# A change to a kernel

A Trainium2 kernel in raw Bass. Each change is traced through the code before it is run; then its result is given, and at the end why.

## The inputs

From the reference program:

~~~python
D_MODEL = 1024
BATCH = 1
SEQ = 256
DEPTH = 2
CHUNK = 64
Q_BLOCK = 128
EPS = 1e-6
A_HEADS = 4
A_QK_DIM = 32
A_V_DIM = 64
B_HEADS = 6
B_DIM = 64
CONV_WIDTH = 4
C_HEADS = 6
C_Q_LORA = 192
C_KV_LORA = 128
C_NOPE = 64
C_ROPE = 32
C_V_DIM = 64
ROPE_THETA = 10000.0
D_MIX = A_HEADS * A_V_DIM + B_HEADS * B_DIM + C_HEADS * C_V_DIM
IN_SIZES = (A_HEADS * A_QK_DIM, A_HEADS * A_QK_DIM, A_HEADS * A_QK_DIM, A_HEADS * A_QK_DIM, A_HEADS * A_V_DIM,
            B_HEADS * B_DIM, B_HEADS * B_DIM, B_HEADS * B_DIM, B_HEADS * B_DIM, B_HEADS, B_HEADS,
            C_Q_LORA, C_KV_LORA, C_ROPE)
IN_WIDTH = sum(IN_SIZES)
D_FF = 3584
N_EXPERTS = 8
TOP_K = 2
EXPERT_BLOCK = 256
kernel_name = "hybrid_hymba_diff_mlstm_mla_moe_block"
~~~

The reference program's inputs, by name, type and shape:

~~~text
x: float32 [1, 256, 1024]
c: float32 [1, 1024]
positions: int32 [1, 256]
w_ada: float32 [2, 2, 1024, 3072]
b_ada: float32 [2, 2, 3072]
g_norm: float32 [2, 4, 1024]
w_in: float32 [2, 1024, 2668]
w_out: float32 [2, 1024, 1024]
lam_q1: float32 [2, 32]
lam_k1: float32 [2, 32]
lam_q2: float32 [2, 32]
lam_k2: float32 [2, 32]
g_diff: float32 [2, 64]
w_conv: float32 [2, 4, 768]
b_conv: float32 [2, 768]
b_igate: float32 [2, 6]
b_fgate: float32 [2, 6]
g_mlstm: float32 [2, 384]
g_q_lat: float32 [2, 192]
g_kv_lat: float32 [2, 128]
w_uq: float32 [2, 192, 576]
w_ukv: float32 [2, 128, 768]
w_gate_d: float32 [1, 1024, 3584]
w_up_d: float32 [1, 1024, 3584]
w_down_d: float32 [1, 3584, 1024]
w_router: float32 [1, 1024, 8]
b_router: float32 [1, 8]
w_gate_e: float32 [1, 8, 1024, 3584]
w_up_e: float32 [1, 8, 1024, 3584]
w_down_e: float32 [1, 8, 3584, 1024]
~~~

## The kernel

This version passes the check below. Parts that the changes do not touch are left out, as marked.

~~~python
from contextlib import ExitStack
import numpy as np
import concourse.bass as bass
from concourse import mybir
F32 = mybir.dt.float32
F32R = mybir.dt.float32r
I32 = mybir.dt.int32
U32 = mybir.dt.uint32
ALU = mybir.AluOpType
ACT = mybir.ActivationFunctionType
AX = mybir.AxisListType
P = 128
T, D, L = 256, 1024, 2
TB = T // P
KD = D // P
CHUNK, EPS = 64, 1e-6
AH, AQ, AV = 4, 32, 64
BH, BD, CW = 6, 64, 4
CH, CQL, CKV, CN, CR, CV = 6, 192, 128, 64, 32, 64
FF, NE = 3584, 8
# ... lines 21 to 27 left out
SLOTS, SW = 7, 256
FT = FF // P
STAGES = FT // 2
EARLY = SLOTS - D // SW
USES = 3 * STAGES
# ... lines 33 to 35 left out
HI = 3
WIDE = 192
SLOTS_E = 2 * SLOTS
C_ID, C_TRI, C_CAUS, C_MU, C_MK, C_IOTA, C_ROT, C_FREQ, C_SEL, C_END = 0, 128, 256, 384, 512, 640, 1152, 1184, 1185, 1193
PAIRS = 2 * T
# ... lines 41 to 62 left out
def weight_uses():
# ... lines 64 to 79 left out
    for s in range(STAGES):
# ... lines 81 to 83 left out
        uses.append(("down", 0, s))
# ... lines 85 to 88 left out
def expert_uses():
    uses = []
    for s in range(STAGES):
        uses += [("gu", s, 0), ("gu", s, 1)]
        if s:
            uses.append(("down", s - 1))
    return uses + [("down", STAGES - 1)]
def pack_weights(inputs):
# ... lines 97 to 101 left out
    for kind, a, b in weight_uses():
# ... lines 103 to 108 left out
        elif kind == "down":
# ... lines 110 to 113 left out
def pack_experts(inputs):
    uses = expert_uses()
    out = np.empty((NE, len(uses), P, KD * SW), np.float32)
    tall = {k: inputs[f"w_{k}_e"][0].reshape(NE, KD, P, STAGES, SW) for k in ("gate", "up")}
    flat = inputs["w_down_e"][0].reshape(NE, STAGES, 2, P, D)
    for i, (kind, s, *half) in enumerate(uses):
        if kind == "down":
            out[:, i].reshape(NE, P, 2, D)[...] = flat[:, s].transpose(0, 2, 1, 3)
        else:
            for g, name in enumerate(("gate", "up")):
                k = slice(half[0] * KD // 2, (half[0] + 1) * KD // 2)
# ... lines 125 to 183 left out
def build(nc, ap, out, ypairs):
# ... lines 185 to 188 left out
    expert_at = {u: i for i, u in enumerate(expert_list)}
    assert len(expert_list) == USES and USES % SLOTS_E == 0
# ... lines 191 to 196 left out
    with ExitStack() as ctx:
        def sb(name, shape, dt=F32):
            return ctx.enter_context(nc.sbuf_tensor(name, shape, dt))
        def ps(name, shape):
            return ctx.enter_context(nc.psum_tensor(name, shape, F32))
        def sem(name):
            return ctx.enter_context(nc.semaphore(name))
# ... lines 204 to 211 left out
        with nc.sbuf_tensor("ring_parts", [P, SLOTS, KD * SW], F32R) as ring_parts:
# ... lines 213 to 216 left out
        with nc.sbuf_tensor("scr_parts", [P, KD * T], F32R) as scr_parts:
            pass
        scr = sb("scr", [P, KD, T])
        with nc.sbuf_tensor("h_parts", [P, 2, KD, T], F32R) as h_parts:
            pass
        tok = sb("tok", [P, TB, D])
        mixT = sb("mixT", [P, KD, T])
        con = sb("con", [P, C_END])
# ... lines 225 to 238 stand in the diff
        lam_in = sb("lam_in", [AQ, 4, L])
        lam_pr = sb("lam_pr", [AQ, 2, L])
        lam_e = sb("lam_e", [P, 2, L])
        lam_v = sb("lam_v", [P, L, 2])
# ... lines 243 to 263 left out
        with nc.sbuf_tensor("parts", [P, ARENA], F32R) as parts:
# ... lines 265 to 319 left out
        h_hi, h_lo = h_parts[:, 0, :, :], h_parts[:, 1, :, :]
# ... lines 321 to 324 left out
        sel = cut_parts("ffn", TB, PAIRS)
        cut("ffn", KD * SW - TB * PAIRS)
        w_hi_e = [scr_parts[:, :], parts[:, 0:KD * SW], cut_parts("ffn", KD * SW)]
        assert len(w_hi_e) == HI
        x_hi, x_lo = ([h_parts[:, i, :, j * P:(j + 1) * P] for j in range(TB)] for i in range(2))
# ... lines 330 to 334 left out
        xs = cut("ffn", KD * PAIRS + PAIRS)
# ... lines 336 to 345 left out
        zero8 = cut("route", NE)
        slot = cut("route", 2 * TB)
        msq = cut("route", TB)
        rstd = cut("route", TB)
# ... lines 350 to 356 stand in the diff
        y2 = tok
        ring_at = top["ffn"]
        ring_e = [ring[:, (n_before + i) % SLOTS, :, :] for i in range(SLOTS)] + [cut("ffn", KD, SW) for _ in range(SLOTS_E - SLOTS)]
        w_lo_e = [ring_parts[:, (n_before + i) % SLOTS, :] for i in range(SLOTS)]
        w_lo_e += [parts[:, ring_at + i * KD * SW:ring_at + (i + 1) * KD * SW] for i in range(SLOTS_E - SLOTS)]
# ... lines 362 to 366 left out
        iota = con[:, C_IOTA:C_IOTA + PAIRS]
# ... lines 368 to 382 left out
        params = [(prow[a:b, i, :], src) for i, rows_ in enumerate((rows1, rows2)) for a, b, src in rows_]
# ... lines 384 to 398 left out
        landed_e = [sem(f"landed_e{i}") for i in range(SLOTS_E)]
# ... lines 400 to 444 left out
        gu_full = sem("gu_full")
        silu_done = sem("silu_done")
        act_ready = sem("act_ready")
# ... lines 448 to 452 left out
        hlo_ready = sem("hlo_ready")
        table_ready = sem("table_ready")
        sel_ready = sem("sel_ready")
        xg_full = sem("xg_full")
# ... lines 457 to 462 stand in the diff
        end_full = sem("end_full")
        y1_scaled = sem("y1_scaled")
        y_summed = sem("y_summed")
        ysq_ready = sem("ysq_ready")
        msq_ready = sem("msq_ready")
        end_rstd = sem("end_rstd")
        conv_hi = sem("conv_hi")
        conv_lo = sem("conv_lo")
        x_split = sem("x_split")
        hi_used = sem("hi_used")
# ... lines 473 to 481 left out
        KINDS = ("gate", "up", "down")
        def dense_use(kind, s):
            return 3 * s + KINDS.index(kind)
        def split_free(d):
            s, kind = divmod(d - SPLITS, 3)
            return (down_done if kind == 2 else gu_full), 2 * s + 2
        def split_after(t):
            s = t // 2 + 1
            if s == STAGES:
                return []
            return [dense_use("down", s)] if t % 2 else [dense_use("gate", s), dense_use("up", s)]
# ... lines 493 to 496 left out
        def experts(eng, name, emit, first_variant=128):
# ... lines 498 to 504 left out
            with nc.body(label("next"), valid_engines=own):
                eng.reg_add(turn, turn, 1)
                eng.br_lt(turn, NE, on_true=label("pick"), on_false=label("done"))
# ... lines 508 to 524 left out
            nc.switch_bb(label("done"))
        def blocks(n):
            return [(j, min(P, n - j * P)) for j in range((n + P - 1) // P)]
        def gate_up_of(m, u):
            w = SW if m > 32 else P
            if m == P:
                return PG[:, u % 2, 0:w], PG[:, u % 2, w:2 * w], slice(0, P), w
            return PG[0:P // 2, u % 2, 0:w], PG[P // 2:P, u % 2, 0:w], slice(P // 2, P), w
# ... lines 533 to 537 left out
        def units(n):
            bl = blocks(n)
            return [(s * len(bl) + j, s, j, m) for s in range(STAGES) for j, m in bl]
# ... lines 541 to 546 left out
        def at_unit(e, n, u):
            return e * FT + (FT + (u + 1) * (2 // len(blocks(n))))
        def at_own(e, n, u):
            return e * FT + (u + 1) * (2 // len(blocks(n)))
        def turns(n):
            bl = [(j, m) for j, m in blocks(n)]
            return [(i, j, m) for i, (j, m) in enumerate(sorted(bl, key=lambda x: x[1]))]
# ... lines 554 to 563 left out
        def _(sp):
# ... lines 565 to 573 left out
            for u, (kind, a, b) in enumerate(uses):
                if u >= SLOTS:
                    sp.wait_ge(*last_reader(*uses[u - SLOTS]))
# ... lines 577 to 582 left out
                src = ap["weights"][0:1, at:at + P * n].rearrange("o (p c) -> p (o c)", p=P)
                if n < KD * SW:
                    src = src.rearrange("p (k c) -> p k c", k=KD)
                at += P * n
                sp.dma_start(slot, src).then_inc(landed[slot_of[u]], 16)
            def expert_use(i, e):
                slot = ring_e[i % SLOTS_E].rearrange("p k c -> p (k c)")
                src = ap["experts"][bass.ds(e * (USES * P) + i * P, P), :]
                sp.dma_start(slot, src).then_inc(landed_e[i % SLOTS_E], 16)
            def last_use(i, e):
                kind, s = expert_list[(i - SLOTS_E) % USES][0:2]
                return down_done if kind == "down" else gu_full, e * FT + ((FT if i >= SLOTS_E else 0) + 2 * s + 2)
            for i in range(EARLY):
                sp.wait_ge(*last_reader(*uses[n_before - SLOTS + i]))
                expert_use(i, 0)
            sp.wait_ge(y_full, 3)
            with sp.Fori(0, NE - 1) as e:
                for i in range(EARLY, USES):
                    sp.wait_ge(*last_use(i, e))
                    expert_use(i, e)
                for i in range(EARLY):
                    sp.wait_ge(*last_use(i, e + 1))
                    expert_use(i, e + 1)
# ... lines 606 to 611 stand in the diff
            sp.wait_ge(out_done, 16 * TB)
        @block.tensor
        def _(pe):
            mm = nc.tensor.matmul
# ... lines 616 to 633 left out
            def stats(kind, n, q):
# ... lines 635 to 645 left out
                for b in range(TB):
                    last = mm(bank[:, b:b + 1], s4[:, b * P:(b + 1) * P], ones[:, 0:1], start=True, stop=True)
# ... lines 648 to 651 left out
                for b in range(TB):
                    last = mm(bank[:, b * P:(b + 1) * P], ones[:, :], diag[:, b, :], start=True, stop=True)
# ... lines 654 to 679 left out
            def split_product(out_, w, x, c, first, last):
                c = slice(c, c + P)
# ... lines 682 to 696 left out
            def down_tile(t):
                d = dense_use("down", t // 2)
                pe.wait_ge(split_lo, d + 1)
                for k in range(KD):
                    last = split_product(Yk[:, k, :], d % SPLITS, (act_hi[:, t % 2, :], act_lo[:, t % 2, :]),
                                         t % 2 * D + k * P, t == 0 and k % 2 == 0, t == FT - 1)
                return last
            def mixer(l):
# ... lines 705 to 726 left out
                def a_unit(h, b):
# ... lines 728 to 730 left out
                    r = slice(AQ * h, AQ * (h + 1))
# ... lines 732 to 838 left out
                for i in range(4):
                    bank = take_sc((("rot", i), l))
                    src = qall[CN:CN + CR, 2 * i:2 * i + 2, :].rearrange("p h t -> p (h t)") if i < 3 else zT[CN:CN + CR, :]
                    n = 2 * T if i < 3 else T
                    mm(bank[CN:CN + CR, 0:n], rot, src, start=True, stop=True).then_inc(sc_full, 1)
# ... lines 844 to 888 left out
                for h in range(BH):
# ... lines 890 to 897 left out
                    r = slice(BD * (h % 2), BD * (h % 2) + BD)
# ... lines 899 to 944 left out
                for c in range(D // SW):
                    s = slot("out", c)
                    for j in range(2):
                        for k in range(KD):
                            last = mm(Yk[:, 2 * c + j, :], ring[:, s, k, j * P:(j + 1) * P], mixT[:, k, :],
# ... lines 950 to 974 left out
            for t in range(FT + 1):
                if t < FT:
                    if t >= 2:
                        pe.wait_ge(act_ready, t - 1)
                    gu_tile(t).then_inc(gu_full, 1)
                if t == 3:
                    ada_columns(ADA_DENSE)
                if t >= 1:
                    pe.wait_ge(act_ready, t)
# ... lines 984 to 1005 left out
            for b in range(TB):
                last = mm(bank[:, b * NE:(b + 1) * NE], s4[:, b * P:(b + 1) * P], strip_sum, start=True, stop=True)
# ... lines 1008 to 1020 left out
            for k in range(KD):
                f = slice(k * P, (k + 1) * P)
# ... lines 1023 to 1028 left out
            pe.sem_inc(ye_ready, 2)
            def landed_unit(e, *unit):
                i = expert_at[unit]
                pe.wait_ge(landed_e[i % SLOTS_E], e * (16 * USES // SLOTS_E) + 16 * (i // SLOTS_E + 1))
                return ring_e[i % SLOTS_E].rearrange("p k c -> p (k c)")
            def turn(e, n, u, m):
                pe.wait_ge(act_ready, at_unit(e, n, u))
                if u >= 2:
                    pe.wait_ge(at_ready, at_own(e, n, u - 2))
                r, width = gate_up_of(m, u)[2:]
                for f in range(width // P):
                    last = mm(tr[u % 2][:, f * P:(f + 1) * P], actK[r, u % 2, f * P:(f + 1) * P], ident[r, :],
# ... lines 1041 to 1050 stand in the diff
                        for i in range(P // n):
                            last = mm(bank[i * n:(i + 1) * n, 0:width], xe[:, k, 0:n],
                                      w[k // 4][:, k % 4, i * width:(i + 1) * width], start=(k == 0), stop=(k == KD - 1))
                    last.then_inc(gu_full, 2)
                def down(s):
                    w = landed_unit(e, "down", s).rearrange("p (f c) -> p f c", f=2)
                    pe.wait_ge(at_ready, at_own(e, n, s))
                    if s == 0:
                        pe.wait_ge(ye_ready, e * 2 + 2)
                    for f in range(2):
                        for o, c, width in outputs(0, n):
                            last = mm(o, actT[:, s % 2, f, 0:n], w[:, f, c:c + width],
                                      start=(s == 0 and f == 0), stop=(s == STAGES - 1 and f == 1))
                    last.then_inc(down_done, 2)
                for i in range(STAGES + 2):
                    if i < STAGES:
                        gate_up(i)
                    if 1 <= i <= STAGES:
# ... lines 1069 to 1085 stand in the diff
                        for k in range(KD // 2):
# ... lines 1087 to 1092 stand in the diff
                            last = mm(bank[:, 0:n], lo[:, k, i // 2, i % 2, :], h_parts[:, 0, h * KD // 2 + k, 0:n],
                                      start=False, stop=(h == 1 and k == KD // 2 - 1), skip_group_check=True)
                    if h == 1:
                        last.then_inc(gu_full, 2)
                def down_rest(s):
                    w = landed_unit(e, "down", s).rearrange("p (f c) -> p f c", f=2)
                    pe.wait_ge(act_ready, e * FT + FT + 2 * s + 2)
                    if s == 0:
                        pe.wait_ge(ye_ready, e * 2 + 2)
                    for f in range(2):
                        for o, c, width in outputs(1, n - P):
                            last = mm(o, wide_act[:, f, P:n], w[:, f, c:c + width],
                                      start=(s == 0 and f == 0), stop=(s == STAGES - 1 and f == 1))
                    last.then_inc(down_done, 1)
                def down_part(s, a, w, opens=False, closes=False):
                    w = w.rearrange("p (f c) -> p f c", f=2)
                    for f in range(2):
                        for o, c, width in outputs(0, P):
                            last = mm(o, a[:, s % 2, f, :], w[:, f, c:c + width],
                                      start=(opens and s == 0 and f == 0), stop=(closes and s == STAGES - 1 and f == 1))
                    return last
                def down(s):
                    q = expert_at["down", s]
                    hi_ready(e, q)
                    pe.wait_ge(at_ready, e * FT + 2 * s + 2)
                    down_part(s, at_hi, w_hi_e[q % HI], opens=True)
# ... lines 1119 to 1136 stand in the diff
                step = 2 // len(bl)
                def gate_up_part(s, h, x, w, opens=False, closes=False):
                    w = w.rearrange("p (k c) -> p k c", k=KD // 2)
                    for i, j, m in bl:
                        bank = PG[:, (s * len(bl) + i) % 2, :]
                        for k in range(KD // 2):
                            last = mm(bank, x[j][:, h * KD // 2 + k, :], w[:, k, :],
                                      start=(opens and k == 0), stop=(closes and k == KD // 2 - 1))
# ... lines 1145 to 1166 stand in the diff
                        u = s * len(bl) + i
                        for f in range(2):
                            for o, c, width in outputs(j, m):
                                last = mm(o, a[:, u % 2, f, :], w[:, f, c:c + width],
                                          start=(opens and s == 0 and f == 0), stop=(closes and s == STAGES - 1 and f == 1))
                        if closes:
                            last.then_inc(down_done, step)
                    return last
                def down(s):
                    q = expert_at["down", s]
                    if s == 0:
                        pe.wait_ge(ye_ready, e * 2 + 2)
                    hi_ready(e, q)
                    pe.wait_ge(at_ready, at_own(e, n, s * len(bl) + len(bl) - 1))
                    down_part(s, at_hi, w_hi_e[q % HI], opens=True)
                    down_part(s, at_lo, w_hi_e[q % HI]).then_inc(hi_used, 1)
                    lo_ready(e, q)
                    down_part(s, at_hi, w_lo_e[q % SLOTS_E], closes=True)
                for s in range(STAGES + 1):
                    if s < STAGES:
                        gate_up(s)
                    if s:
                        down(s - 1)
                    if s < STAGES:
                        for i, j, m in bl:
                            turn(e, n, s * len(bl) + i, m)
            def expert(e, n):
                pe.wait_ge(xe_ready, e + 1)
# ... lines 1195 to 1207 left out
        def _(act_e):
# ... lines 1209 to 1236 left out
            def mixer(l):
# ... lines 1238 to 1339 left out
                run(mixT[:, 0:2, :], bank.rearrange("p (a t) -> p a t", a=2), ACT.Copy, scale=gd[:, l:l + 1]).then_inc(free, 1)
                bank, free = tr_item("mt3")
                run(mixT[:, 6:8, :], bank.rearrange("p (a t) -> p a t", a=2), ACT.Copy).then_inc(free, 1)
            ae.dma_start(con[:, :], ap["consts"]).then_inc(x_in, 16)
            ae.dma_start(tok[:, :, :], ap["x"][0].rearrange("(b p) d -> p b d", p=P)).then_inc(x_in, 16)
            with nc.allow_non_contiguous_dma(reason="a few hundred single parameters, once"):
                for dst, src in params:
                    ae.dma_start(dst, src).then_inc(param_in, 16)
# ... lines 1348 to 1376 left out
            for i in range(2):
                k = slice(i * KD // 2, (i + 1) * KD // 2)
# ... lines 1379 to 1382 left out
            for t in range(FT):
                ae.wait_ge(gu_full, t + 1)
                if t >= 2:
                    ae.wait_ge(act_ready, t - 1)
# ... lines 1387 to 1391 left out
            squares_post(1, down_done, FT)
# ... lines 1393 to 1406 left out
            for k in range(0, KD, 2):
                ae.wait_ge(xg_full, k + 1)
                run(xs[:, k * PAIRS:(k + 1) * PAIRS], xg_banks[k], ACT.Copy).then_inc(xs_ready, 1)
            for b in range(TB):
                ae.sem_inc(y_stored[b], 16)
            ae.wait_ge(table_ready, 1)
            ae.wait_ge(xs_ready, KD)
            def silu(e, n, u, m):
                gate, up, r, width = gate_up_of(m, u)
                ae.wait_ge(gu_full, at_unit(e, n, u))
# ... lines 1417 to 1425 stand in the diff
            def turned_hi(e, n, u, m):
                ae.wait_ge(tp_full, at_own(e, n, u))
                if u >= 2:
                    ae.wait_ge(down_done, at_unit(e, n, u - 2))
                run(at_hi[:, u % 2, :, 0:m], turned_of(m, u), ACT.Copy).then_inc(athi_ready, 2 // len(blocks(n)))
# ... lines 1431 to 1437 stand in the diff
                def evict(s):
                    ae.wait_ge(gu_full, e * FT + FT + 2 * s + 2)
                    for i, pair in enumerate((PG, TRB)):
                        last = run(wide_lo[:, 2 * i:2 * i + 2, 0:n], pair[:, :, n:2 * n], ACT.Copy)
                    last.then_inc(low_copied, 1)
                    ae.wait_ge(act_ready, e * FT + FT + 2 * s + 1)
# ... lines 1444 to 1451 stand in the diff
                    elif s < STAGES - 1:
                        weights_hi(e, expert_at["gu", s + 1, 0])
                    evict(s)
                    if 0 < s < STAGES - 1:
                        weights_hi(e, expert_at["gu", s + 1, 1])
                    weights_hi(e, expert_at["down", s])
# ... lines 1458 to 1465 stand in the diff
                    while done < min(3 * s + 5, USES):
                        weights_hi(e, done)
                        done += 1
                    for i, j, m in bl:
                        turned_hi(e, n, s * len(bl) + i, m)
                    if done < USES:
                        weights_hi(e, done)
                        done += 1
# ... lines 1474 to 1479 stand in the diff
                for j, m in blocks(n):
                    for piece, c, width in outputs(j, m):
                        if c < D // 2:
                            last = run(yeK[0:m, j, c:c + width], piece, ACT.Copy)
                last.then_inc(ye_ready, 1)
                ae.wait_ge(ye_ready, e * 2 + 4)
                start = ae.value_load(first[0:1, bass.ds(e, 1)], min_val=0, max_val=PAIRS)
                for j, m in blocks(n):
# ... lines 1488 to 1493 stand in the diff
                run(y1[:, b, :], y1[:, b, :], ACT.Copy, scale=gt2[:, b, 0:1]).then_inc(y1_scaled, 1)
            for b in range(TB):
                ae.wait_ge(y_summed, b + 1)
                run(mixT[:, 4 * b:4 * b + 4, :].rearrange("p k t -> p (k t)"), y2[:, b, :], ACT.Square,
                    accum_out=msq[:, b:b + 1]).then_inc(ysq_ready, 1)
        @block.vector
        def _(ve):
# ... lines 1501 to 1515 left out
            def mean(kind, n):
                bank, free = tr_item(kind, n, "partial")
                V.tensor_copy(s4[:, :], bank[:, 0:T]).then_inc(free, 1)
# ... lines 1519 to 1521 left out
                for b in range(TB):
                    last = V.tensor_scalar(diag[:, b, :], ident, root_[:, b:b + 1], None, ALU.mult)
# ... lines 1524 to 1545 left out
            def ada(third):
# ... lines 1547 to 1551 left out
                m = slice(g * KD, (g + 1) * KD)
# ... lines 1553 to 1561 left out
            def mixer(l):
# ... lines 1563 to 1632 left out
                G = slice(0, BH)
                zero = scr[G, 7, :]
                mark(V.scalar_tensor_tensor(g_f[G, :], g_f[G, :], 0.0, g_e[G, :], ALU.min, ALU.subtract))
                settle()
                mark(V.tensor_tensor_scan(g_b[G, :], g_f[G, :], zero, 0.0, ALU.add, ALU.add))
                settle()
                mark(V.tensor_tensor(g_a[G, :], g_i[G, :], g_b[G, :], ALU.subtract))
# ... lines 1640 to 1644 left out
                V.tensor_scalar(g_m[G, :], g_m[G, :], -1.0, None, ALU.mult).then_inc(gates_ready, 1)
# ... lines 1646 to 1748 left out
                V.tensor_copy(mixT[:, 5, :], bank[:, T:2 * T]).then_inc(free, 1)
# ... lines 1750 to 1787 left out
            for l in range(L):
                mark(V.tensor_tensor(lam_v[:, l, 1:2], lam_e[:, 1, l:l + 1], lam_e[:, 0, l:l + 1], ALU.subtract))
# ... lines 1790 to 1801 left out
            def split(d):
                ve.wait_ge(split_hi, d + 1)
                V.tensor_tensor(w_lo[d % SPLITS],
                                ring[:, slot_of[slot_of_dense(d)], :, :].rearrange("p k c -> p (k c)"),
                                w_hi[d % SPLITS].bitcast(F32), ALU.subtract).then_inc(split_lo, 1)
            for i in range(2):
                k = slice(i * KD // 2, (i + 1) * KD // 2)
                ve.wait_ge(h_hi_ready, i + 1)
                V.tensor_tensor(h_lo[:, k, :], hT[:, k, :], h_hi[:, k, :].bitcast(F32), ALU.subtract).then_inc(h_lo_ready, 1)
            for d in range(3):
                split(d)
            for t in range(FT):
# ... lines 1814 to 1820 left out
                V.tensor_tensor(act_lo[:, t % 2, :], act[:, t % 2, :], act_hi[:, t % 2, :].bitcast(F32),
                                ALU.subtract).then_inc(act_ready, 1)
# ... lines 1823 to 1832 left out
            V.tensor_copy(s4[:, :], bank[:, 0:T]).then_inc(free, 1)
# ... lines 1834 to 1843 left out
            V.tensor_tensor(gt2[:, :, 0:1], mx8[:, :, 1:2], mx8[:, :, 0:1], ALU.subtract).then_inc(gap_ready, 1)
# ... lines 1845 to 1852 left out
            for q in range(4):
                o = slice((q % 2) * 512, (q % 2 + 1) * 512)
                ve.wait_ge(htok_ready, q + 1)
                V.tensor_tensor(htok_lo[:, q // 2, o], Y[:, q, :], htok_hi[:, q // 2, o].bitcast(F32),
                                ALU.subtract).then_inc(hlo_ready, 1)
# ... lines 1858 to 1862 left out
            mark(V.tensor_tensor(upto, upto, total, ALU.subtract))
# ... lines 1864 to 1884 left out
            ve.sem_inc(table_ready, 1)
# ... lines 1886 to 1892 left out
            for k in range(1, KD, 2):
                ve.wait_ge(xg_full, k + 1)
                V.tensor_copy(xs[:, k * PAIRS:(k + 1) * PAIRS], xg_banks[k]).then_inc(xs_ready, 1)
            def gated(e, n, u, m):
                gate, up, r, width = gate_up_of(m, u)
                ve.wait_ge(silu_done, at_unit(e, n, u))
                V.tensor_tensor(actK[r, u % 2, 0:width], up, sgK[r, u % 2, 0:width],
                                ALU.mult).then_inc(act_ready, 2 // len(blocks(n)))
            def weights_lo(e, q):
                ve.wait_ge(conv_hi, e * USES + q + 1)
                V.tensor_tensor(w_lo_e[q % SLOTS_E], ring_e[q % SLOTS_E].rearrange("p k c -> p (k c)"),
                                w_hi_e[q % HI].bitcast(F32), ALU.subtract).then_inc(conv_lo, 1)
            def turned_lo(e, n, u, m):
# ... lines 1906 to 1908 left out
                V.tensor_tensor(at_lo[:, u % 2, :, 0:m], turned_of(m, u), at_hi[:, u % 2, :, 0:m].bitcast(F32),
                                ALU.subtract).then_inc(at_ready, 2 // len(blocks(n)))
            def turned_whole(e, n, u, m):
                ve.wait_ge(tp_full, at_own(e, n, u))
# ... lines 1913 to 1930 stand in the diff
                        ve.wait_ge(at_ready, e * FT + 2 * s)
                    for f, pair in enumerate((PG, TRB)):
                        last = V.tensor_tensor(wide_gu[:, f, :, 0:n], pair[:, :, 0:n], wide_lo[:, 2 * f:2 * f + 2, 0:n], ALU.add)
                    last.then_inc(act_ready, 1)
                    ve.wait_ge(silu_done, e * FT + FT + 2 * s + 2)
                    V.tensor_tensor(wide_act[:, :, 0:n], wide_act[:, :, 0:n], wide_gu[:, :, 0, 0:n],
                                    ALU.mult).then_inc(act_ready, 1)
                    ve.wait_ge(athi_ready, e * FT + 2 * s + 2)
                    V.tensor_tensor(at_lo[:, s % 2, :, :], wide_act[:, :, 0:P], at_hi[:, s % 2, :, :].bitcast(F32),
                                    ALU.subtract).then_inc(at_ready, 2)
                def down_lo(s):
                    ve.wait_ge(down_done, e * FT + FT + 2 * s + 1)
                    weights_lo(e, expert_at["down", s])
                for q in range(HI):
                    weights_lo(e, q)
                for s in range(STAGES):
                    if s == 0:
                        weights_lo(e, expert_at["gu", 1, 1])
                    else:
                        down_lo(s - 1)
                        if s < STAGES - 1:
                            weights_lo(e, expert_at["gu", s + 1, 0])
                    gated_wide(s)
                    if 0 < s < STAGES - 1:
                        weights_lo(e, expert_at["gu", s + 1, 1])
# ... lines 1956 to 1968 stand in the diff
                for s in range(STAGES):
                    for i, j, m in bl:
                        gated(e, n, s * len(bl) + i, m)
                    while done < min(3 * s + 5, USES):
                        weights_lo(e, done)
                        done += 1
                    for i, j, m in bl:
                        turned_lo(e, n, s * len(bl) + i, m)
                    if done < USES:
                        weights_lo(e, done)
# ... lines 1979 to 1984 stand in the diff
                for j, m in blocks(n):
                    for piece, c, width in outputs(j, m):
# ... lines 1987 to 1992 stand in the diff
            for b in range(TB):
                ve.wait_ge(y1_scaled, b + 1)
                ve.wait_ge(y_back[b], 32)
                V.scalar_tensor_tensor(y2[:, b, :], y2[:, b, :], gt2[:, b, 3:4], y1[:, b, :], ALU.mult,
# ... lines 1997 to 2013 left out
        def _(po):
            G = nc.gpsimd
            def roots(name, n):
                G.tensor_tensor(rs[:, MS[name], 0:n], ms[:, MS[name], 0:n], half[:, 0:n], ALU.pow).then_inc(rstd_ready, 1)
            def norm_roots(kind, n):
                po.wait_ge(*tr_done(kind, n, "total"))
                G.tensor_tensor(root_[:, :], meps[:, :], half[:, 0:TB], ALU.pow).then_inc(rstd_ready, 1)
            def update(n):
                for k in range(KD // 2):
                    po.wait_ge(upd_ready, KD * n + k + 1)
                    G.tensor_tensor(xT[:, k, :], xT[:, k, :], scr[:, k, :], ALU.add).then_inc(x_upd, 1)
            def mixer(l):
                for b in range(TB):
                    po.wait_ge(*pj_done(f"lat{b}", l))
                G.tensor_copy(latn[:, :, 320:352], lat[:, :, LATW - CR:LATW]).then_inc(kr_ready, 1)
                po.wait_ge(mean_ready, 3 * l + 1)
                po.wait_ge(kr_ready, l + 1)
                roots(("c", l), 4)
                R = slice(CN, CN + CR)
                cs = cos[R, :].rearrange("p (o t) -> p o t", o=1)
                po.wait_ge(*pj_done("uq1", l))
                po.wait_ge(*pj_done("uq2", l))
                po.wait_ge(rope_set, 2)
                po.wait_ge(rstd_ready, RS[("c", l)] + 1)
                G.tensor_tensor(qcos[R, 0:CH, :], qall[R, :, :], cs.to_broadcast([CR, CH, T]), ALU.mult).then_inc(qcos_ready, 1)
                G.tensor_tensor(qcos[R, CH, :], zT[R, :], cos[R, :], ALU.mult).then_inc(qcos_ready, 1)
                po.wait_ge(*sc_done("rot", 3, l))
                po.wait_ge(qcos_ready, 2 * (l + 1))
                G.tensor_copy(kall[R, :, :], kro[R, :].rearrange("p (o t) -> p o t", o=1).to_broadcast([CR, CH, T])).then_inc(rope_done, 1)
                po.wait_ge(obt_tanh, l + 1)
                po.wait_ge(rope_done, l + 1)
                G.tensor_scalar(obt, obt, 1.0, 0.5, ALU.add, ALU.mult).then_inc(obt_ready, 1)
                po.wait_ge(mean_ready, 3 * l + 2)
                roots(("a", l), 8)
                po.wait_ge(mean_ready, 3 * l + 3)
                roots(("b", l), 12)
            G.memset(ones[:, :], 1.0).then_inc(const_set, 1)
            G.memset(half[:, :], -0.5).then_inc(const_set, 1)
            G.memset(ccol[:, :, :], 0.0).then_inc(const_set, 1)
            G.memset(wr[:, :, NE:32], 0.0).then_inc(const_set, 1)
            po.wait_ge(const_set, 4)
# ... lines 2055 to 2063 left out
            po.wait_ge(y_full, 3)
            G.memset(xs[:, KD * PAIRS:], 0.0).then_inc(pad_zero, 1)
            po.wait_ge(pad_zero, 1)
            po.wait_ge(xs_ready, KD)
            po.wait_ge(table_ready, 1)
            with po.Fori(0, NE) as e:
# ... lines 2070 to 2076 stand in the diff
            for b in range(TB):
                po.wait_ge(y_stored[b], 16 * NE + 16)
            for b in range(TB):
                for c, to in enumerate((y1, y2)):
                    po.indirect_dma_start(to[:, b, :], None, ypairs[0:PAIRS, :],
                                          bass.IndirectOffsetOnAxis(row_of[:, 2 * b + c:2 * b + c + 1], 0)).then_inc(y_back[b], 16)
            for b in range(TB):
                po.wait_ge(msq_ready, b + 1)
                G.tensor_tensor(rstd[:, b:b + 1], msq[:, b:b + 1], half[:, 0:1], ALU.pow).then_inc(end_rstd, 1)
# ... lines 2086 to 2088 left out
def kernel(**inputs):
# ... lines 2090 to 2100 left out
    ypairs = nc.dram_tensor("ypairs", (PAIRS + T, D), F32, kind="Internal").ap()
# ... lines 2102 to 2104 left out
~~~

## The check

Each version is built for the chip and then run in the instruction-level simulator with its race detector on. The run must end, and the outputs must be finite and agree with the reference within bounds. A version can fail by a data race, a semaphore race, a deadlock, NaN or inf, wrong values, a read of memory that it has not written, or a refusal by the build. The simulator fills memory that was never written with NaN and refuses most reads of bytes that still belong to an earlier tile. The race detector takes semaphore waits and drains, with what follows from them, as order. Queue order serves between TensorE's matmuls and transposes, except in the row-tile case below; on another engine it does not order a compute instruction's write after an earlier compute instruction's read, whatever the distance. It also counts as data races, when nothing orders them, two engines on one PSUM bank and 32-partition quadrant, reads included; two matmuls from different row tiles of one tiling mode into one bank and quadrant; and two Pool instructions in which different Q7 cores both read or both write the same 16 partitions, the cores being counted from each operand's start partition. A wait on an engine's compute instruction covers its earlier compute instructions. Most reads of SBUF or PSUM bytes last written under another tensor's name are refused, padding included.

## Change 1, to the kernel above

~~~diff
--- before.py
+++ after.py
@@ -225,14 +225,15 @@
         ones = sb("ones", [P, P])
         pcol = sb("pcol", [P, 2, P])
         ccol = sb("ccol", [P, KD, 32])
-        s4 = sb("s4", [P, T])
+        strip = sb("strip", [P, 2 * T])
+        s4 = strip[:, 0:T]
         with nc.sbuf_tensor("arow_parts", [P, 2 * SW], F32R) as arow_parts:
             pass
         arow = sb("arow", [P, 2, SW])
         prow = arow[:, :, 0:P]
         meps = sb("meps", [P, TB])
         root_ = sb("root_", [P, TB])
-        diag = sb("diag", [P, TB, P])
+        diag = strip[:, T:2 * T].rearrange("p (b t) -> p b t", b=TB)
         mod = sb("mod", [P, 2 * L, 24])
         gs = sb("gs", [P, 2 * L, KD])
         gg = sb("gg", [P, 2 * L, KD])
@@ -350,7 +351,7 @@
         wide_lo = con[:, C_TRI:C_TRI + 4 * WIDE].rearrange("p (b t) -> p b t", b=4)
         wide_gu = shaped(rope[:, 0:4 * WIDE], 2, 2, WIDE)
         wide_act = wide_gu[:, :, 1, :]
-        xe = mixT
+        xe = strip[:, :].rearrange("p (k t) -> p k t", k=KD)
         yeK = hT.rearrange("p k t -> p (k t)").rearrange("p (b d) -> p b d", b=TB)
         htok_hi, htok_lo = (h_parts[:, i, :, :].rearrange("p k t -> p (k t)").rearrange("p (b d) -> p b d", b=TB) for i in range(2))
         y1 = scr.rearrange("p k t -> p (k t)").rearrange("p (b d) -> p b d", b=TB)
@@ -457,6 +458,8 @@
         xs_ready = sem("xs_ready")
         pad_zero = sem("pad_zero")
         xe_ready = sem("xe_ready")
+        xr_ready = sem("xr_ready")
+        x_rest = sem("x_rest")
         y_stored = [sem(f"y_stored{i}") for i in range(TB)]
         y_back = [sem(f"y_back{i}") for i in range(TB)]
         diag8_ready = sem("diag8_ready")
@@ -606,6 +609,9 @@
             for i in range(EARLY, USES):
                 sp.wait_ge(*last_use(i, NE - 1))
                 expert_use(i, NE - 1)
+            for i in range(HI):
+                sp.wait_ge(*last_use(i, NE))
+                sp.sem_inc(landed_e[i], 16)
             for b in range(TB):
                 sp.wait_ge(out_ready, b + 1)
                 sp.dma_start(out[0][b * P:(b + 1) * P, :], y1[:, b, :]).then_inc(out_done, 16)
@@ -1041,10 +1047,13 @@
                               start=True, stop=True)
                 last.then_inc(tp_full, 2 // len(blocks(n)))
             def expert_whole(e, n):
+                pe.sem_inc(hi_used, USES)
                 def gate_up(s):
                     w = [landed_unit(e, "gu", s, h).rearrange("p (k c) -> p k c", k=KD // 2) for h in range(2)]
                     if s >= 2:
                         pe.wait_ge(act_ready, at_unit(e, n, s - 2))
+                    if s < 2:
+                        hi_ready(e, s + 1)
                     bank = PG[:, s % 2, :]
                     width = gate_up_of(n, s)[3]
                     for k in range(KD):
@@ -1069,17 +1078,15 @@
                         turn(e, n, i - 1, n)
                     if i >= 2:
                         down(i - 2)
-                pe.sem_inc(hi_used, USES)
             def hi_ready(e, q):
                 pe.wait_ge(conv_hi, e * USES + q + 1)
             def lo_ready(e, q):
                 pe.wait_ge(conv_lo, e * USES + q + 1)
             def expert_wide(e, n):
                 banks = [PG[:, 0, :], PG[:, 1, :], tr[0], tr[1]]
-                def gate_up_half(s, h):
+                def gate_up_high(s, h):
                     q = expert_at["gu", s, h]
                     hi = w_hi_e[q % HI].rearrange("p (k g f c) -> p k f g c", k=KD // 2, g=2, f=2)
-                    lo = w_lo_e[q % SLOTS_E].rearrange("p (k g f c) -> p k f g c", k=KD // 2, g=2, f=2)
                     hi_ready(e, q)
                     for i, bank in enumerate(banks):
                         both = bank[:, 0:2 * n].rearrange("p (v t) -> p v t", v=2)
@@ -1087,6 +1094,9 @@
                             last = mm(both, hi[:, k, i // 2, i % 2, :], h_parts[:, :, h * KD // 2 + k, 0:n],
                                       start=(h == 0 and k == 0), stop=False, skip_group_check=True)
                     last.then_inc(hi_used, 1)
+                def gate_up_low(s, h):
+                    q = expert_at["gu", s, h]
+                    lo = w_lo_e[q % SLOTS_E].rearrange("p (k g f c) -> p k f g c", k=KD // 2, g=2, f=2)
                     lo_ready(e, q)
                     for i, bank in enumerate(banks):
                         for k in range(KD // 2):
@@ -1119,18 +1129,21 @@
                     down_part(s, at_lo, w_hi_e[q % HI]).then_inc(hi_used, 1)
                     lo_ready(e, q)
                     down_part(s, at_hi, w_lo_e[q % SLOTS_E], closes=True).then_inc(down_done, 1)
-                pe.wait_ge(x_split, e * 4 + 4)
-                for s in range(STAGES + 1):
+                pe.wait_ge(x_split, e * 4 + 6)
+                gate_up_high(0, 0)
+                gate_up_high(0, 1)
+                gate_up_low(0, 0)
+                gate_up_low(0, 1)
+                for s in range(1, STAGES + 1):
                     if s < STAGES:
-                        if s:
-                            pe.wait_ge(act_ready, e * FT + FT + 2 * s - 1)
-                        gate_up_half(s, 0)
-                    if s:
-                        down_rest(s - 1)
+                        pe.wait_ge(act_ready, e * FT + FT + 2 * s - 1)
+                        gate_up_high(s, 0)
+                        gate_up_low(s, 0)
+                    down_rest(s - 1)
                     if s < STAGES:
-                        gate_up_half(s, 1)
-                    if s:
-                        down(s - 1)
+                        gate_up_high(s, 1)
+                        gate_up_low(s, 1)
+                    down(s - 1)
                 pe.sem_inc(tp_full, FT)
             def expert_split(e, n):
                 bl = turns(n)
@@ -1145,22 +1158,32 @@
                         if closes:
                             last.then_inc(gu_full, step)
                     return last
+                def gate_up_high(s, h):
+                    q = expert_at["gu", s, h]
+                    hi_ready(e, q)
+                    gate_up_part(s, h, x_hi, w_hi_e[q % HI], opens=(h == 0))
+                    gate_up_part(s, h, x_lo, w_hi_e[q % HI]).then_inc(hi_used, 1)
+                def gate_up_low(s, h):
+                    q = expert_at["gu", s, h]
+                    lo_ready(e, q)
+                    gate_up_part(s, h, x_hi, w_lo_e[q % SLOTS_E], closes=(h == 1))
                 def gate_up(s):
                     for i, j, m in bl:
                         u = s * len(bl) + i
                         if u >= 2:
                             pe.wait_ge(act_ready, at_unit(e, n, u - 2))
-                    for h in range(2):
-                        q = expert_at["gu", s, h]
-                        hi_ready(e, q)
-                        if s == 0 and h == 0:
-                            pe.wait_ge(x_split, e * 4 + 2)
-                        gate_up_part(s, h, x_hi, w_hi_e[q % HI], opens=(h == 0))
-                        if s == 0 and h == 0:
-                            pe.wait_ge(x_split, e * 4 + 4)
-                        gate_up_part(s, h, x_lo, w_hi_e[q % HI]).then_inc(hi_used, 1)
-                        lo_ready(e, q)
-                        gate_up_part(s, h, x_hi, w_lo_e[q % SLOTS_E], closes=(h == 1))
+                    if s == 0:
+                        pe.wait_ge(x_split, e * 4 + 6)
+                        if n > WIDE:
+                            pe.wait_ge(x_rest, e * 2 + 2)
+                        gate_up_high(s, 0)
+                        gate_up_high(s, 1)
+                        gate_up_low(s, 0)
+                    else:
+                        gate_up_high(s, 0)
+                        gate_up_low(s, 0)
+                        gate_up_high(s, 1)
+                    gate_up_low(s, 1)
                 def down_part(s, a, w, opens=False, closes=False):
                     w = w.rearrange("p (f c) -> p f c", f=2)
                     for i, j, m in bl:
@@ -1417,9 +1440,9 @@
                 if u >= 2:
                     ae.wait_ge(act_ready, at_unit(e, n, u - 2))
                 run(sgK[r, u % 2, 0:width], gate, ACT.Silu).then_inc(silu_done, 2 // len(blocks(n)))
-            def weights_hi(e, q):
+            def weights_hi(e, q, not_first=True):
                 ae.wait_ge(landed_e[q % SLOTS_E], e * (16 * USES // SLOTS_E) + 16 * (q // SLOTS_E + 1))
-                if q >= HI:
+                if q >= HI or not_first:
                     ae.wait_ge(hi_used, e * USES + (q - HI + 1))
                     ae.wait_ge(conv_lo, e * USES + (q - HI + 1))
                 run(w_hi_e[q % HI], ring_e[q % SLOTS_E].rearrange("p k c -> p (k c)"), ACT.Copy).then_inc(conv_hi, 1)
@@ -1431,7 +1454,7 @@
             def expert_whole(e, n):
                 for u, s, j, m in units(n):
                     silu(e, n, u, m)
-                ae.sem_inc(conv_hi, USES)
+                ae.sem_inc(conv_hi, USES - HI)
                 ae.sem_inc(athi_ready, FT)
                 ae.sem_inc(low_copied, STAGES)
             def expert_wide(e, n):
@@ -1444,8 +1467,6 @@
                     run(wide_gu[:, :, 0, 0:n], wide_gu[:, :, 0, 0:n], ACT.Silu).then_inc(silu_done, 2)
                     ae.wait_ge(act_ready, e * FT + FT + 2 * s + 2)
                     run(at_hi[:, s % 2, :, :], wide_act[:, :, 0:P], ACT.Copy).then_inc(athi_ready, 2)
-                for q in range(HI):
-                    weights_hi(e, q)
                 for s in range(STAGES):
                     if s == 0:
                         weights_hi(e, expert_at["gu", 1, 1])
@@ -1458,8 +1479,7 @@
             def expert_split(e, n):
                 bl = turns(n)
                 done = HI + 1
-                for q in range(done):
-                    weights_hi(e, q)
+                weights_hi(e, HI)
                 for s in range(STAGES):
                     for i, j, m in bl:
                         silu(e, n, s * len(bl) + i, m)
@@ -1474,6 +1494,8 @@
                 ae.sem_inc(low_copied, STAGES)
             def expert(e, n):
                 (expert_whole if n < P else expert_split if n % P == 0 else expert_wide)(e, n)
+                for q in range(HI):
+                    weights_hi(e + 1, q)
                 ae.wait_ge(down_done, e * FT + 2 * FT)
                 for b in range(TB):
                     ae.wait_ge(y_stored[b], e * 16 + 16)
@@ -1488,6 +1510,8 @@
                     ae.dma_start(ypairs[bass.ds(start + j * P, m), :], yeK[0:m, j, :]).then_inc(y_stored[j], 16)
                 if len(blocks(n)) == 1:
                     ae.sem_inc(y_stored[1], 16)
+            for q in range(HI):
+                weights_hi(0, q, not_first=False)
             experts(ae, "act", expert)
             for b in range(TB):
                 ae.wait_ge(y_back[b], 32)
@@ -1913,18 +1937,21 @@
                 if u >= 2:
                     ve.wait_ge(down_done, at_unit(e, n, u - 2))
                 V.tensor_copy(actT[:, u % 2, :, 0:m], turned_of(m, u)).then_inc(at_ready, 2 // len(blocks(n)))
+            def tokens_split(e):
+                ve.wait_ge(xr_ready, e + 1)
+                c = slice(0, WIDE)
+                V.tensor_copy(h_parts[:, 0, :, c], mixT[:, :, c]).then_inc(x_split, 2)
+                ve.wait_ge(x_split, e * 4 + 4)
+                V.tensor_tensor(h_parts[:, 1, :, c], mixT[:, :, c], h_parts[:, 0, :, c].bitcast(F32),
+                                ALU.subtract).then_inc(x_split, 2)
             def expert_whole(e, n):
+                ve.sem_inc(conv_lo, USES)
+                ve.sem_inc(x_rest, 2)
                 for u, s, j, m in units(n):
                     gated(e, n, u, m)
                     turned_whole(e, n, u, m)
-                ve.sem_inc(conv_lo, USES)
-                ve.sem_inc(x_split, 4)
             def expert_wide(e, n):
-                ve.wait_ge(xe_ready, e + 1)
-                V.tensor_copy(h_parts[:, 0, :, 0:n], xe[:, :, 0:n]).then_inc(x_split, 2)
-                ve.wait_ge(x_split, e * 4 + 2)
-                V.tensor_tensor(h_parts[:, 1, :, 0:n], xe[:, :, 0:n], h_parts[:, 0, :, 0:n].bitcast(F32),
-                                ALU.subtract).then_inc(x_split, 2)
+                ve.sem_inc(x_rest, 2)
                 def gated_wide(s):
                     ve.wait_ge(low_copied, e * STAGES + (s + 1))
                     if s:
@@ -1956,13 +1983,14 @@
                 down_lo(STAGES - 1)
             def expert_split(e, n):
                 bl = turns(n)
-                ve.wait_ge(xe_ready, e + 1)
-                for i, j, m in bl:
-                    V.tensor_copy(x_hi[j], xe[:, :, j * P:(j + 1) * P]).then_inc(x_split, 2 // len(bl))
-                ve.wait_ge(x_split, e * 4 + 2)
-                for i, j, m in bl:
-                    V.tensor_tensor(x_lo[j], xe[:, :, j * P:(j + 1) * P], x_hi[j].bitcast(F32),
-                                    ALU.subtract).then_inc(x_split, 2 // len(bl))
+                if n > WIDE:
+                    c = slice(WIDE, n)
+                    V.tensor_copy(h_parts[:, 0, :, c], mixT[:, :, c]).then_inc(x_rest, 1)
+                    ve.wait_ge(x_rest, e * 2 + 1)
+                    V.tensor_tensor(h_parts[:, 1, :, c], mixT[:, :, c], h_parts[:, 0, :, c].bitcast(F32),
+                                    ALU.subtract).then_inc(x_rest, 1)
+                else:
+                    ve.sem_inc(x_rest, 2)
                 done = HI + 1
                 for q in range(done):
                     weights_lo(e, q)
@@ -1979,6 +2007,7 @@
                         done += 1
             def expert(e, n):
                 (expert_whole if n < P else expert_split if n % P == 0 else expert_wide)(e, n)
+                tokens_split(e + 1)
                 ve.wait_ge(down_done, e * FT + 2 * FT)
                 for b in range(TB):
                     ve.wait_ge(y_stored[b], e * 16 + 16)
@@ -1987,6 +2016,8 @@
                         if c >= D // 2:
                             last = V.tensor_copy(yeK[0:m, j, c:c + width], piece)
                 last.then_inc(ye_ready, 1)
+            ve.sem_inc(x_split, 2)
+            tokens_split(0)
             experts(ve, "dve", expert)
             def halves(banks):
                 return [(banks[i], slice(i * 512, (i + 1) * 512)) for i in range(2)]
@@ -2070,7 +2101,12 @@
                 start = po.value_load(first[0:1, bass.ds(e, 1)], min_val=0, max_val=PAIRS)
                 po.wait_ge(gu_full, e * FT + FT)
                 src = xs[:, bass.ds(start, KD * PAIRS)].rearrange("p (k s) -> p k s", k=KD)
-                G.tensor_copy(xe[:, :, :], src[:, :, 0:T]).then_inc(xe_ready, 1)
+                po.wait_ge(x_split, e * 4 + 2)
+                G.tensor_copy(xe, src[:, :, 0:P // 2]).then_inc(xe_ready, 1)
+                G.tensor_copy(mixT[:, :, :], src[:, :, 0:T]).then_inc(xr_ready, 1)
+            po.sem_inc(xr_ready, 1)
+            po.wait_ge(x_split, 4 * NE + 6)
+            po.wait_ge(conv_hi, USES * NE + HI)
             po.wait_ge(down_done, FT * NE + FT)
             for k in range(KD):
                 G.tensor_scalar(diag8[:, k, :], ident, gg[:, 3, k:k + 1], None, ALU.mult).then_inc(diag8_ready, 1)
~~~

### Trace

1. Hunks in order.
- a. `s4` and `diag` become the halves of one tensor `strip` [128, 512].
- b. `xe` moves from `mixT` to `strip` as [128, 8, 64].
- c. New semaphores `xr_ready`, `x_rest`.
- d. SP: three `sem_inc(landed_e[i], 16)` after `last_use(i, NE)`.
- e. PE `expert_whole`: `hi_used` += USES moves to the top; `hi_ready(e, s + 1)` for s < 2.
- f. PE `expert_wide`: high and low halves split; waits `x_split` e*4+6.
- g. PE `expert_split`: same split; waits `x_split` e*4+6 and `x_rest` e*2+2.
- h. ACT `weights_hi`: waits also for q < HI; whole path adds USES − HI to `conv_hi`; q = 0..2 of expert e+1 are converted at the end of expert e; prologue for expert 0.
- i. DVE: `tokens_split`; `conv_lo` += USES moves to the top of the whole path; `x_rest`; `x_split` += 2 and `tokens_split(0)` before the loop.
- j. Pool: waits `x_split` e*4+2, copies to `xe` and to `mixT`; tail increments and waits.

2. Constants. FT = 28, STAGES = 14, USES = 42, SLOTS_E = 14, HI = 3, EARLY = 3. The last three uses of an expert are 39 = gu(13,1), 40 = down(12), 41 = down(13).

3. `strip`. `s4` and `diag` occupy disjoint columns, and all accesses go under the one name `strip`. `xe` needs 8 × 64 = 512 columns, which fits. Whole variants have n < 128 and `P // n` groups, so n ≤ 64 if n divides 128; the variant list is left out. The order between the router's last `s4` read and Pool's first `xe` write runs through `table_ready` and `xs_ready`, which follow the routing.

4. `x_split` counts. The prologue gives 2, and `tokens_split(0)` gives 4 and then 6; its inner wait e*4+4 = 4 matches. `tokens_split(e)` ends at 4e+6, which is PE's wait. Pool at trip e waits 4e+2, the end of `tokens_split(e−1)`, the last reader of the old `mixT` in 0:192. The reads of columns 192:256 for expert e−1 precede the `weights_lo` calls that gate the final `gu_full`, and Pool waits `gu_full` e*FT+FT, so that write is ordered. `tokens_split(8)` ends at 38 = 4·NE+6, Pool's tail wait, with `xr_ready` 9 supplied by the tail `sem_inc`.

5. Does `tokens_split(e + 1)` overwrite `h_parts` under PE's reads of expert e? It waits `xr_ready` e+2, which Pool gives after `gu_full` (e+1)·28+28, the last gate/up of expert e. For e+1 = 8 the tail `sem_inc` has no such wait. DVE has by then waited `silu_done` or `low_copied` for the last stage, which follow `gu_full` at its final value, so the write is ordered by that chain.

6. Deadlock at the expert boundary? ACT's `weights_hi(e + 1, q)` waits `landed_e[q]` ≥ 48(e+1)+16, `hi_used` and `conv_lo` ≥ 42(e+1)+q−2, that is uses 39..41 of expert e. SP loads use q of e+1 after `last_use(q, e + 1)`: entry (q−14) mod 42 = 28..30 at (e+1)·28+2s+2, mid-expert e. For e+1 = 8, SP supplies 48·8+16 by `sem_inc`. `hi_used` for down(13) needs nothing of expert e+1. DVE reaches `weights_lo(e, 41)` before `tokens_split`. No cycle shows. `conv_hi` totals 3 + 42·8 = 339 = USES·NE + HI.

7. The dummy conversion for e+1 = 8 reads `ring_e[0..2]`, still holding uses 28..30 of expert 7, already landed and waited. It writes `w_hi_e[0]` = `scr_parts`, which aliases `y1`. Pool's gather into `y1` comes after its wait on `conv_hi` 339, which closes that conflict.

8. The prologue `weights_hi(0, q, not_first=False)` stands where expert 0's first conversions stood, after ACT's waits on `table_ready` and `xs_ready`. Its order against earlier users of `scr_parts` is unchanged.

9. Whole path, early `hi_used` and `conv_lo`. PE adds 42 after `xe_ready` e+1, when all its readers of `w_hi_e` from e−1 have been issued. ACT waited `down_done` of e−1 at its own expert end, so those reads are complete before ACT writes for e+1. DVE's `weights_lo(e−1, 41)` precedes PE's closing down, which the same wait covers. ACT's write for (e+1, q) over its own write for (e, q) sits behind `gu_full` waits, which follow `hi_ready(e, 1)` and `hi_ready(e, 2)`; these waits cover conversions q = 0..2. They also order the SP refill of `ring_e[0..2]`: slot 2 is released at `gu_full` for s = 1, after `hi_ready(e, 2)` = 42e+3. The data side is deliberate and closes.

10. Can an early bulk increment meet a wait meant for another increment? PE's `sem_inc(hi_used, 42)` at whole expert e is a sequencer instruction. The Trainium skill, PSUM — Partial Sum Buffer, states that such an instruction waits only for dispatch, not completion. ACT's waits for (e, q) are `hi_used` ≥ 42e−2..42e, meant for uses 39..41 of e−1. If e−1 was split, the engine increments for 40 and 41 could be in flight. PE, however, waits `lo_ready(e−1, 41)` before its closing down, and `weights_lo(41)` does not wait on `hi_used` 41. `hi_used` for 39 and 40: nothing within e−1 waits on these values, since `weights_hi(e−1, 41)` waits only 42(e−1)+39, use 38. PE then passes `xe_ready` e+1, which follows `gu_full` of e−1 and so covers use 39 only. The increments of down(12) and down(13) are not waited on by PE or Pool before the `sem_inc`. Partial cover: `turn` for stage 13 and `at_ready`, waited in down(13), follow down(12) on PE, which covers use 40. Use 41 stays uncovered: `down_part(s, at_lo, ...).then_inc(hi_used, 1)` can be in flight when the +42 fires.

11. Consequence. ACT's `weights_hi(e, 2)` waits `hi_used` ≥ 42e. The +42 at the top of whole expert e can meet this wait before use 41's own increment, taking 42e−1 to 42e+41. ACT would then overwrite `w_hi_e[41 % 3 = 2]`. Its other wait, `conv_lo` ≥ 42e, follows `conv_hi` 41 only. Lines 1195 to 1207, after the `xe_ready` wait, are left out, as is the PE side of `experts`. In practice PE waits `lo_ready(e−1, 41)` after issuing the hi matmuls, which gives no formal order. The previous code placed this increment at the end of the expert, behind many waits. The fault needs a split or wide expert followed by a whole one; with 512 pairs over 8 experts (mean 64) and `first_variant=128`, counts on both sides of 64 are likely.

12. DVE likewise: `ve.sem_inc(conv_lo, USES)` at the top follows DVE's `down_done` wait of e−1, which covers `weights_lo(41)` through `lo_ready`. That one closes. `ve.sem_inc(x_rest, 2)` follows the same wait and closes as well.

13. Weighing. The counts balance and no deadlock or unwritten read shows. The one open item is steps 10 and 11: the early `pe.sem_inc(hi_used, USES)` is unordered with the last `hi_used` increment of a preceding split or wide expert and with ACT's wait at 42e. It depends on routing and on left-out lines, but on the printed lines a semaphore race is the forecast.

Verdict before the run: it fails with a semaphore race (chance of passing: 40 in 100).

### Result

The version failed with a semaphore race.

~~~text
SemaphoreRace: PE (I-6555) increments semaphore 205:hi_used from 126 to 168 and is not ordered after Activation (I-12595)'s wait for it >= 126, which can be met by PE (I-5787) (incremented it to 126) and also by this update: on hardware the wait may pass after either.
~~~

## Trying a fix

Steps 10 and 11 found it: with e = 3, I-5787 is use 41's increment to 126, I-6555 the +42. PE's `hi_ready(e, 2)` supplies order after ACT's wait. `po.sem_inc(xr_ready, 1)` races alike; step 7 overlooks `ring_parts` writes by `weights_lo` after split or wide expert 7.

~~~diff
--- before.py
+++ after.py
@@ -612,5 +612,5 @@
             for i in range(HI):
                 sp.wait_ge(*last_use(i, NE))
-                sp.sem_inc(landed_e[i], 16)
+                expert_use(i, NE - 1)
             for b in range(TB):
                 sp.wait_ge(out_ready, b + 1)
@@ -1048,5 +1048,4 @@
                 last.then_inc(tp_full, 2 // len(blocks(n)))
             def expert_whole(e, n):
-                pe.sem_inc(hi_used, USES)
                 def gate_up(s):
                     w = [landed_unit(e, "gu", s, h).rearrange("p (k c) -> p k c", k=KD // 2) for h in range(2)]
@@ -1055,4 +1054,6 @@
                     if s < 2:
                         hi_ready(e, s + 1)
+                    if s == 1:
+                        pe.sem_inc(hi_used, USES)
                     bank = PG[:, s % 2, :]
                     width = gate_up_of(n, s)[3]
@@ -2105,4 +2106,5 @@
                 G.tensor_copy(xe, src[:, :, 0:P // 2]).then_inc(xe_ready, 1)
                 G.tensor_copy(mixT[:, :, :], src[:, :, 0:T]).then_inc(xr_ready, 1)
+            po.wait_ge(x_split, 4 * NE + 2)
             po.sem_inc(xr_ready, 1)
             po.wait_ge(x_split, 4 * NE + 6)
~~~

The +42 now follows the conversion behind ACT's wait at 42e, and no conversion of expert e needs it, so no cycle arises. Pool's tail increment follows `tokens_split(7)`, which ends at 34. Three real loads keep the 16 per slot and rewrite the bytes under the name `ring`; `conv_hi` 339 still closes them. The totals are unchanged. The remaining risk is a later fault at the tail or in left-out lines. Chance of passing: 77 in 100.

The patched version read memory that it had not written, or went out of bounds.

~~~text
RuntimeError: Attempt to read data for sbuf tensor mixT (id: 14) accessed memory that's potentially conflicting with
  - h_parts (line 220, 
~~~

### A second try, on top of the first

The semaphore race is no longer reported; another fault that it hid now shows. The message, cut after `h_parts (line 220,`, refuses a read of `mixT` over bytes written as `h_parts`. `h_parts` holds 2 × 8 × 256 = 4096 words and gives its space back; `tok` and `mixT`, 2048 words each, follow it, so `h_parts[:, 1]` lies on `mixT`. `tokens_split(e)` thus writes the low parts over the columns 0:192 it has just read. Pool rewrites `mixT` in each of its eight trips, but for `tokens_split(8)` the tail gives only `sem_inc`, so that call reads low parts of `tokens_split(7)`. The first patch kept that bare increment. The repair must write `mixT` there, after PE's last gate/up read of the low parts, as the loop does through `gu_full`.

~~~diff
--- before.py
+++ after.py
@@ -2106,6 +2106,7 @@
                 G.tensor_copy(xe, src[:, :, 0:P // 2]).then_inc(xe_ready, 1)
                 G.tensor_copy(mixT[:, :, :], src[:, :, 0:T]).then_inc(xr_ready, 1)
+            po.wait_ge(gu_full, NE * FT + FT)
             po.wait_ge(x_split, 4 * NE + 2)
-            po.sem_inc(xr_ready, 1)
+            G.memset(mixT[:, :, :], 0.0).then_inc(xr_ready, 1)
             po.wait_ge(x_split, 4 * NE + 6)
             po.wait_ge(conv_hi, USES * NE + HI)
~~~

The memset gives `tokens_split(8)` finite bytes written under `mixT`. `gu_full` 252 follows PE's last reads of `h_parts`, and `x_split` 34 follows the last split of columns 0:192, so the write is ordered; neither wait needs the ninth split. `xr_ready` still ends at 9. The wait on `x_split` 38 keeps the dummy's write to `tok` before the gather into `y2`. The remaining risk is the tail and left-out code not yet reached. Chance of passing: 80 in 100.

The patched version passed the check.

The race and the refused read are no longer reported; the patched version was not run on a chip. Moving the +42 cures the race and keeps the early conversions. The memset feeds a dummy split whose parts no expert uses, so it meets the naming rule only. No run tested the `xr_ready` order or the three tail loads alone. "The repair must write `mixT` there" is too strong: leaving out the dummy split would also serve.

## Why change 1 failed

By the race rule, a further increment that could also meet a wait is safe when ordered after that wait, or after the increments that the wait counted; the bulk `hi_used` increment had neither. In the passing kernel ACT waited on `hi_used` only `if q >= HI`, so no wait at 42e existed.

The second fault has its own rule, from the check: most reads of SBUF or PSUM bytes last written under another tensor's name are refused. Before the change no split ran for a ninth expert, so each read of the token copy followed Pool's own write to `mixT`.

The Trainium skill, PSUM — Partial Sum Buffer, says a sequencer increment can fire while earlier matmuls are in flight. After a split or wide expert, ACT could then overwrite `w_hi_e[2]` under them. The message reports the missing order, not such an overwrite, so harm on a chip is not settled.

The trace in hindsight. Steps 10 and 11 decided it, and the run settles step 11's doubt about routing and left-out PE lines. Step 12 holds: `conv_lo` += USES follows the increments that ACT's wait counted, through `lo_ready` and `down_done`.

Step 13's "The one open item" is false. Pool's tail `po.sem_inc(xr_ready, 1)` directly follows expert 7's `mixT` copy and could take `xr_ready` from 7 to 8 before that copy completes (not run alone). Its "no deadlock or unwritten read shows" missed the refused read: step 4 counted `tokens_split(8)` up to 38 but did not ask what `mixT` then holds, with `h_parts` lying over it.

Step 7's "still holding uses 28..30" fails after a split or wide expert 7, where `weights_lo` writes over those slots; which kind expert 7 was is not shown. That `ring` lies over `ring_parts` rests on left-out lines.

Step 9's "The data side is deliberate and closes" checked ACT's writes for e+1 only; its write for (e, 2) over reads of expert e−1 is what step 11 leaves open.

Steps 3 and 8 rested on left-out lines.

To carry over. When a `sem_inc` that stands in for skipped work is added or moved, or new waits are added on its semaphore, list every wait value it can reach. For each, find the line that orders the increment after that wait or after the increments it counted. Where a `sem_inc` lets a dummy last trip run, also check under which name the bytes it reads were last written.
